# Input projection moved to a dense 560-column token layout, with the copies that restore the padded layout

A Trainium2 kernel in raw Bass, reviewed for correctness before it was run.

## The reference

~~~python
import math
import jax, jax.numpy as jnp
from jax import lax
import numpy as np
D_MODEL = 1024
BATCH = 1
SEQ = 512
DEPTH = 1
DEC_BATCH = 1
DEC_SEQ = 32
PAST_LEN = 1024
CHUNK = 64
N_META = 16
CONV_CH = 512
CONV_WIDTH = 31
SB_HEADS = 8
SB_HEAD_DIM = 64
SB_WIDTH = SB_HEADS * SB_HEAD_DIM
MIX_WIDTH = CONV_CH + SB_WIDTH
IN_WIDTH = 2 * CONV_CH + 3 * SB_WIDTH
Q_BLOCK = 128
N_GROUPS = 4
EXPERTS_PER_GROUP = 8
N_EXPERTS = N_GROUPS * EXPERTS_PER_GROUP
TOP_K = 2
D_EXPERT = 256
EPS = 1e-6
kernel_name = 'hymba_conformer_stickbreak_hmoe_stream'
def rmsnorm(x, g):
    xf = x.astype(jnp.float32)
    y = xf * lax.rsqrt(jnp.mean(xf * xf, axis=-1, keepdims=True) + EPS)
    return (y * g.astype(jnp.float32)).astype(x.dtype)
def layernorm(x, g, b):
    xf = x.astype(jnp.float32)
    mu = jnp.mean(xf, axis=-1, keepdims=True)
    var = jnp.mean(jnp.square(xf - mu), axis=-1, keepdims=True)
    y = (xf - mu) * lax.rsqrt(var + EPS)
    return (y * g.astype(jnp.float32) + b.astype(jnp.float32)).astype(x.dtype)
def causal_dwconv(u_hist, w, b):
    y = lax.conv_general_dilated(u_hist, w[:, None, :], window_strides=(1,), padding='VALID',
                                 dimension_numbers=('NWC', 'WIO', 'NWC'),
                                 feature_group_count=CONV_CH)
    return y + b
def sb_block(q, k, v, q_start):
    scale = 1.0 / math.sqrt(SB_HEAD_DIM)
    z = jnp.einsum('bqhd,bkhd->bhqk', q.astype(jnp.float32), k.astype(jnp.float32)) * scale
    t = q_start + jnp.arange(q.shape[1])
    s = jnp.arange(k.shape[1])
    vis = s[None, :] < t[:, None]
    log_keep = jnp.where(vis, jax.nn.log_sigmoid(-z), 0.0)
    later = lax.cumsum(log_keep, axis=3, reverse=True) - log_keep
    w = jnp.where(vis, jnp.exp(jax.nn.log_sigmoid(z) + later), 0.0)
    return jnp.einsum('bhqk,bkhd->bqhd', w, v.astype(jnp.float32))
def stick_breaking(q, k, v, q_start):
    tq = q.shape[1]
    outs = []
    for s0 in range(0, tq, Q_BLOCK):
        s1 = min(s0 + Q_BLOCK, tq)
        n_keys = q_start + s1
        outs.append(sb_block(q[:, s0:s1], k[:, :n_keys], v[:, :n_keys], q_start + s0))
    return jnp.concatenate(outs, axis=1)
def head_rmsnorm(o, g):
    y = o * lax.rsqrt(jnp.mean(o * o, axis=-1, keepdims=True) + EPS)
    b, t = o.shape[0], o.shape[1]
    return y.reshape(b, t, SB_WIDTH) * g.astype(jnp.float32)
def hier_moe(h, w_rg, b_rg, w_re, b_re, w_e_in, w_e_out):
    b, t, d = h.shape
    hf = h.reshape(b * t, d)
    lg = (hf @ w_rg).astype(jnp.float32) + b_rg.astype(jnp.float32)
    p_g = jax.nn.softmax(lg, axis=-1)
    g_sel = jnp.argmax(lg, axis=-1)
    p_g_sel = jnp.max(p_g, axis=-1, keepdims=True)
    le = ((hf @ w_re).astype(jnp.float32) + b_re.astype(jnp.float32)).reshape(-1, N_GROUPS, EXPERTS_PER_GROUP)
    le_sel = jnp.einsum('nge,ng->ne', le, jax.nn.one_hot(g_sel, N_GROUPS, dtype=jnp.float32))
    p_e = jax.nn.softmax(le_sel, axis=-1)
    top_p, top_i = lax.top_k(p_e, TOP_K)
    top_p = top_p / jnp.sum(top_p, axis=-1, keepdims=True)
    expert_id = g_sel[:, None] * EXPERTS_PER_GROUP + top_i
    gates = jnp.sum(jax.nn.one_hot(expert_id, N_EXPERTS, dtype=jnp.float32)
                    * (p_g_sel * top_p)[..., None], axis=1)
    out = jnp.zeros((b * t, d), jnp.float32)
    for e in range(N_EXPERTS):
        gu = hf @ w_e_in[e]
        act = jax.nn.silu(gu[:, :D_EXPERT]) * gu[:, D_EXPERT:]
        out = out + gates[:, e:e + 1] * (act @ w_e_out[e]).astype(jnp.float32)
    return out.astype(h.dtype).reshape(b, t, d)
def layer(x, conv_hist, k_past, v_past, p):
    (g_mix, w_in, conv_w, conv_b, ln_g, ln_b, g_sb, w_out,
     g_ffn, w_rg, b_rg, w_re, b_re, w_e_in, w_e_out) = p
    b, t, _ = x.shape
    h = rmsnorm(x, g_mix)
    proj = h @ w_in
    a_val, a_gate, q, k, v = jnp.split(
        proj, [CONV_CH, 2 * CONV_CH, 2 * CONV_CH + SB_WIDTH, 2 * CONV_CH + 2 * SB_WIDTH], axis=-1)
    u = a_val * jax.nn.sigmoid(a_gate)
    u_hist = jnp.concatenate([conv_hist, u], axis=1)
    a_out = jax.nn.silu(layernorm(causal_dwconv(u_hist, conv_w, conv_b), ln_g, ln_b))
    q = q.reshape(b, t, SB_HEADS, SB_HEAD_DIM)
    k = k.reshape(b, t, SB_HEADS, SB_HEAD_DIM)
    v = v.reshape(b, t, SB_HEADS, SB_HEAD_DIM)
    if k_past is None:
        k_all, v_all, q_start = k, v, 0
    else:
        k_all = jnp.concatenate([k_past, k], axis=1)
        v_all = jnp.concatenate([v_past, v], axis=1)
        q_start = k_past.shape[1]
    b_out = head_rmsnorm(stick_breaking(q, k_all, v_all, q_start), g_sb).astype(x.dtype)
    x = x + jnp.concatenate([a_out, b_out], axis=-1) @ w_out
    x = x + hier_moe(rmsnorm(x, g_ffn), w_rg, b_rg, w_re, b_re, w_e_in, w_e_out)
    return x, k, v, u_hist[:, -(CONV_WIDTH - 1):]
def setup_inputs(seed: int = 0) -> dict:
    key = jax.random.key(seed)
    ks = jax.random.split(key, 24)
    f32 = jnp.float32
    nrm = lambda k, shape, s: jax.random.normal(k, shape, f32) * s
    return {
        'x_prompt': nrm(ks[0], (BATCH, SEQ, D_MODEL), 1.0),
        'x_sample': nrm(ks[1], (DEC_BATCH, DEC_SEQ, D_MODEL), 1.0),
        'cache_k': nrm(ks[2], (DEPTH, DEC_BATCH, PAST_LEN, SB_HEADS, SB_HEAD_DIM), 1.0),
        'cache_v': nrm(ks[3], (DEPTH, DEC_BATCH, PAST_LEN, SB_HEADS, SB_HEAD_DIM), 1.0),
        'cache_conv': nrm(ks[4], (DEPTH, DEC_BATCH, CONV_WIDTH - 1, CONV_CH), 0.5),
        'meta_tokens': nrm(ks[5], (N_META, D_MODEL), 1.0),
        'g_mix': 1.0 + nrm(ks[6], (DEPTH, D_MODEL), 0.02),
        'w_in': nrm(ks[7], (DEPTH, D_MODEL, IN_WIDTH), D_MODEL ** -0.5),
        'conv_w': nrm(ks[8], (DEPTH, CONV_WIDTH, CONV_CH), CONV_WIDTH ** -0.5),
        'conv_b': nrm(ks[9], (DEPTH, CONV_CH), 0.02),
        'conv_ln_g': 1.0 + nrm(ks[10], (DEPTH, CONV_CH), 0.02),
        'conv_ln_b': nrm(ks[11], (DEPTH, CONV_CH), 0.02),
        'g_sb': 1.0 + nrm(ks[12], (DEPTH, SB_WIDTH), 0.02),
        'w_out': nrm(ks[13], (DEPTH, MIX_WIDTH, D_MODEL), MIX_WIDTH ** -0.5),
        'g_ffn': 1.0 + nrm(ks[14], (DEPTH, D_MODEL), 0.02),
        'w_router_group': nrm(ks[15], (DEPTH, D_MODEL, N_GROUPS), D_MODEL ** -0.5),
        'b_router_group': nrm(ks[16], (DEPTH, N_GROUPS), 0.01),
        'w_router_expert': nrm(ks[17], (DEPTH, D_MODEL, N_EXPERTS), D_MODEL ** -0.5),
        'b_router_expert': nrm(ks[18], (DEPTH, N_EXPERTS), 0.01),
        'w_expert_in': nrm(ks[19], (DEPTH, N_EXPERTS, D_MODEL, 2 * D_EXPERT), D_MODEL ** -0.5),
        'w_expert_out': nrm(ks[20], (DEPTH, N_EXPERTS, D_EXPERT, D_MODEL), D_EXPERT ** -0.5),
        'g_final': 1.0 + nrm(ks[21], (D_MODEL,), 0.02),
    }
def reference(x_prompt, x_sample, cache_k, cache_v, cache_conv, meta_tokens,
              g_mix, w_in, conv_w, conv_b, conv_ln_g, conv_ln_b, g_sb, w_out,
              g_ffn, w_router_group, b_router_group, w_router_expert, b_router_expert,
              w_expert_in, w_expert_out, g_final):
    meta = jnp.broadcast_to(meta_tokens[None].astype(x_prompt.dtype), (x_prompt.shape[0], N_META, D_MODEL))
    xp = jnp.concatenate([meta, x_prompt], axis=1)
    xs = x_sample
    kp_l, vp_l, cp_l, ks_l, vs_l, cs_l = [], [], [], [], [], []
    for l in range(DEPTH):
        p = (g_mix[l], w_in[l], conv_w[l], conv_b[l], conv_ln_g[l], conv_ln_b[l], g_sb[l], w_out[l],
             g_ffn[l], w_router_group[l], b_router_group[l], w_router_expert[l], b_router_expert[l],
             w_expert_in[l], w_expert_out[l])
        zero_hist = jnp.zeros((xp.shape[0], CONV_WIDTH - 1, CONV_CH), xp.dtype)
        xp, kp, vp, cp = layer(xp, zero_hist, None, None, p)
        xs, ksn, vsn, csn = layer(xs, cache_conv[l], cache_k[l], cache_v[l], p)
        kp_l.append(kp); vp_l.append(vp); cp_l.append(cp)
        ks_l.append(ksn); vs_l.append(vsn); cs_l.append(csn)
    y_prompt = rmsnorm(xp, g_final)[:, N_META:]
    y_sample = rmsnorm(xs, g_final)
    new_k_prompt = jnp.stack(kp_l)
    new_v_prompt = jnp.stack(vp_l)
    new_conv_prompt = jnp.stack(cp_l)
    new_k_sample = jnp.stack(ks_l)
    new_v_sample = jnp.stack(vs_l)
    new_conv_sample = jnp.stack(cs_l)
    return (y_prompt, y_sample, new_k_prompt, new_v_prompt, new_conv_prompt,
            new_k_sample, new_v_sample, new_conv_sample)
_drawn_inputs = setup_inputs
def setup_inputs(seed=0):
    import zlib
    import numpy as np
    out = dict(_drawn_inputs(seed))
    spreads = {}
    factors = {'conv_ln_b': 3.663,
     'g_ffn': 2.726,
     'b_router_group': 8.0,
     'b_router_expert': 4.091,
     'g_final': 2.749}
    for name, (base, spread) in spreads.items():
        noise = np.random.default_rng([zlib.crc32(name.encode()), seed]).standard_normal(out[name].shape)
        drawn = base * np.exp(spread * noise) if base else spread * noise
        out[name] = __import__('jax').numpy.asarray(drawn.astype(out[name].dtype))
    for name, factor in factors.items():
        out[name] = (out[name] * factor).astype(out[name].dtype)
    return out
~~~

## The kernel before

This version passed the check below.

Parts that the change does not touch are left out, as marked.

~~~python
from contextlib import ExitStack
import concourse.bass as bass
from concourse import mybir
ALU = mybir.AluOpType
ACT = mybir.ActivationFunctionType
AX = mybir.AxisListType
F32 = mybir.dt.float32
F32R = mybir.dt.float32r
BF16 = mybir.dt.bfloat16
I32 = mybir.dt.int32
U32 = mybir.dt.uint32
P = 128
D = 1024
KD = D // P
CC = 512
NI = CC // P
HEADS, HD = 8, 64
META, SEQ, TS, PAST = 16, 512, 32, 1024
TP = META + SEQ
S0 = TP + 16
COLS = S0 + TS
HALF = COLS // 2
ROWS = [P, P, P, P, COLS - 4 * P]
NC = len(ROWS)
TAPS = 31
HIST = TAPS - 1
UW = HIST + TP + HIST + TS
US = HIST + TP
EPS = 1e-6
NEG = -1.0e30
NG, EPG, NE, FE = 4, 8, 32, 256
TILE = 64
NTILE = COLS // TILE
BIGF = 65536.0
PAIRS = NE // 2
RING = 3
WI_SLOTS, WO_SLOTS, ROW_BUFS = 7, 7, 1
HALVED = 2
TAPS_EARLY = (10, 13, 13, 9, 9, 9, 9, 9, 13)
WV_PARTS = 4
ROUNDED_AT = {1: 1, 2: 2, 0: 3, 3: 4, 4: 5}
TAPS_STEP = (1, 2, 2, 1, 2, 2, 1, 2, 2, 1, 3, 2, 2, 1, 2, 1, 2, 2, 0, 0, 0, 0, 3)
MEAN_AT = 26
LAG = 4
WSLOTS = 6
WARM = 12
HSLOTS = 3
MORE_TURNED, MORE_XT, MORE_GU, MORE_SIL, MORE_ACT, MORE_ACT_TURNED, MORE_ACT_T, MORE_ROWS, MORE_SCALED = range(1, 10)
MORE = MORE_SCALED
def build(nc, x_prompt, x_sample, cache_k, cache_v, cache_conv, meta, g_mix, w_in, conv_w, conv_b,
          ln_g, ln_b, g_sb, w_out, g_ffn, w_rg, b_rg, w_re, b_re, w_ei, w_eo, g_fin,
          y_p, y_s, nk_p, nv_p, ncv_p, nk_s, nv_s, ncv_s):
    with ExitStack() as ctx:
        def sb(name, shape, dt=F32):
            return ctx.enter_context(nc.sbuf_tensor(name, shape, dt))
        def sem(name):
            return ctx.enter_context(nc.semaphore(name))
        ps = ctx.enter_context(nc.psum_tensor("ps", [P, 8, 512], F32))
        x = sb("x", [P, NC, D])
        def sb_rounded(name, cols):
            with nc.sbuf_tensor(name, [P, cols], F32R) as t:
# ... lines 62 to 68 left out
        lowf = low[:, :]
        ht = lowf[:, 0:4608].rearrange("p (k t) -> p k t", k=KD)
        qk = lowf[:, 4608:9216].rearrange("p (k t) -> p k t", k=KD)
        vflat = lowf[:, 9216:11776]
# ... lines 73 to 96 left out
        wout = cw[:, :].rearrange("p (k n) -> p k n", k=8)
        def part(lo, n):
            return big[:, lo:lo + n]
        win = [part(s * 1024, 1024).rearrange("p (k n) -> p k n", k=KD) for s in range(WSLOTS)]
# ... lines 101 to 120 left out
        sq1 = part(14336, D)
        def two(lo):
            return part(lo, 1024).rearrange("p (a t) -> p a t", a=2)
        za = [two(1024 * b) for b in range(2)]
# ... lines 125 to 159 left out
        GU_BANK = (2, 3, 7)
# ... lines 161 to 167 left out
        fill = cw[:, 0:576]
        def late(lo, n):
            return cw[:, 2048 + lo:2048 + lo + n]
        def early(lo, n):
            return rest[:, 1672 + lo:1672 + lo + n]
        lg = vflat[:, 2336:2336 + NC * 36].rearrange("p (c n) -> p c n", c=NC)
# ... lines 174 to 211 left out
        h2_dram = nc.dram_tensor("h2_dram", (COLS, D), F32, kind="Internal").ap()
        tab_dram = nc.dram_tensor("tab_dram", (COLS * NE, 4), F32, kind="Internal").ap()
        y_dram = nc.dram_tensor("y_dram", (2 * COLS, D), F32, kind="Internal").ap()
# ... lines 215 to 337 left out
        N_CONST = 16
        EARLY_CONST = 9
# ... lines 340 to 358 left out
        NS = len(steps)
# ... lines 360 to 364 left out
        NQ = len(order)
# ... lines 366 to 369 left out
        NORM_AT = (few_end + 6, few_end + 9, few_end + 13)
        assert all(NORM_AT[i] >= pair_end[i] + 4 for i in range(3)) and NORM_AT[2] == NQ + 1
        SUM_BANK = (1, 1, 1, 0)
        CK_AT = {0: 2, 1: 3, 3: 4, 4: 5, 6: 6, 7: 7}
        CK_BANK = (0, 1, 3, 7, 3, 7, 3, 7)
        for q, n in CK_AT.items():
            assert all(p["q"] > q + 1 for p in few if p["unit"] == 0 and not p["own"] and p["b"] == 7 - n)
        KO_AT = {0: 10, 1: 13, 2: 13, 3: 19, 4: 21}
        KO_BANK = (3, 7, 3, 3, 7)
        KO_COPIED = {0: 9, 1: 12, 2: 13, 3: 18, 4: 19}
# ... lines 380 to 411 left out
        def _(sp):
# ... lines 413 to 415 left out
            for r, g in enumerate((g_mix, conv_b, ln_g, ln_b, g_sb)):
                lo = 0 if r == 0 else 8 + 4 * (r - 1)
                k = 8 if r == 0 else 4
                sp.dma_start(vecrow[lo:lo + k, :], g[0].rearrange("(k n) -> k n", k=k)).then_inc(vec_loaded, 16)
            w3 = w_in[0].rearrange("(k p) n -> p k n", p=P)
            def load_x(c):
                lo = P * c - META
                sp.dma_start(x[:, c, :], xp[lo:lo + P]).then_inc(x_loaded[c], 16)
            for part4 in range(WV_PARTS):
                sp.dma_start(wv[:, 2 * part4:2 * part4 + 2, :], w3[:, 2 * part4:2 * part4 + 2, 4 * CC:5 * CC]).then_inc(wv_loaded[part4], 16)
# ... lines 426 to 432 left out
            sp.dma_start(convrow[0:TAPS, :], conv_w[0]).then_inc(convw_loaded, 16)
            sp.dma_start(histrow[0:HIST, :], cache_conv[0, 0]).then_inc(hist_loaded, 16)
            starts = []
            for i in range(NI):
# ... lines 437 to 439 left out
            for j, lo in enumerate(starts):
                if j >= WSLOTS:
                    sp.wait_ge(proj_done, j - WSLOTS + 1)
                sp.dma_start(win[j % WSLOTS], w3[:, :, lo:lo + P]).then_inc(win_loaded[j % WSLOTS], 16)
                if j >= 16 - 9:
                    r = j - (16 - 9)
# ... lines 446 to 455 left out
            sp.wait_ge(v_ready, NC + 1)
            sp.dma_start(nv_p[0, 0, 512:TP].rearrange("t h d -> t (h d)"), v[0:16, 4, :]).then_inc(small_stored, 16)
            sp.dma_start(nv_s[0, 0].rearrange("t h d -> t (h d)"), v[32:64, 4, :]).then_inc(small_stored, 16)
            def store_ko(c):
# ... lines 460 to 462 left out
                else:
                    sp.dma_start(nk_p[0, 0, 512:TP].rearrange("t h d -> t (h d)"), ko[c][0:16, :]).then_inc(ko_stored, 16)
                    sp.dma_start(nk_s[0, 0].rearrange("t h d -> t (h d)"), ko[c][32:64, :]).then_inc(ko_stored, 16)
            for c in range(3):
# ... lines 467 to 478 left out
            def store_small():
                sp.wait_ge(co_ready, 2)
                sp.dma_start(ncv_p[0, 0], co[0][0:HIST, :]).then_inc(small_stored, 16)
                sp.dma_start(ncv_s[0, 0], co[1][0:HIST, :]).then_inc(small_stored, 16)
            def load_wi(e):
                if e >= WI_SLOTS:
                    sp.wait_ge(gu_done, (e - WI_SLOTS) // 2 + 1)
                rows = w_ei[0, e].rearrange("(p k) n -> p k n", p=P)
                if e % WI_SLOTS == 5:
                    for ks, dst in wi5:
                        sp.dma_start(dst, rows[:, ks]).then_inc(wi_loaded[5], 16)
                else:
                    sp.dma_start(wi[e % WI_SLOTS], rows).then_inc(wi_loaded[e % WI_SLOTS], 16)
# ... lines 492 to 563 left out
            for c in range(NC):
                for k, dst in enumerate((y0[c], y1[c])):
                    lo = k * COLS + P * c
                    sp.dma_start(dst[0:ROWS[c], :], y_dram[lo:lo + ROWS[c], :]).then_inc(y_loaded[c], 16)
            for c in range(NC):
                sp.wait_ge(yo_ready, c + 1)
# ... lines 570 to 578 left out
        def _(pool):
            done = [0]
            def const(ins):
                done[0] += 1
                ins.then_inc(const_ready, 1)
            def settled():
                pool.wait_ge(const_ready, done[0])
# ... lines 586 to 618 left out
            for i in range(NI):
                pool.wait_ge(qk_done, 2 * i + 2)
                for r in range(2):
                    pool.tensor_copy(qpair[64 * r:64 * r + 64, :, i, 32 * r:32 * r + 32],
                                     qt[64 * r:64 * r + 64, i, 512:COLS].rearrange("p (a t) -> p a t", a=2)).then_inc(qpair_ready, 1)
            pool.wait_ge(z_ready, 1)
            pool.memset(headsum, 0.0).then_inc(pool_chain, 1)
            pool.wait_ge(pool_chain, 2)
            for r in (0, 64):
                pool.memset(headsum[r:r + 64, r:r + 64], -0.5 / HD).then_inc(pool_chain, 1)
            pool.wait_ge(pool_chain, 4)
            pool.memset(eps[:, :], EPS).then_inc(pool_chain, 1)
# ... lines 631 to 702 left out
            def gather(g):
# ... lines 704 to 708 left out
                pool.indirect_dma_start(
                    out=xg[b], out_offset=None, in_=h2_dram,
                    in_offset=bass.IndirectOffsetOnAxis(ap=idx[b].bitcast(U32), axis=0),
                    bounds_check=COLS - 1, oob_is_err=False).then_inc(gathered[b], 16)
            def gates(g):
                if g >= ROW_BUFS:
# ... lines 715 to 742 left out
            def more(n, e, t):
# ... lines 744 to 749 left out
                pool.indirect_dma_start(
                    out=xg[0][0:TILE], out_offset=None, in_=h2_dram,
                    in_offset=bass.IndirectOffsetOnAxis(ap=idx[0][0:TILE].bitcast(U32), axis=0),
                    bounds_check=COLS - 1, oob_is_err=False).then_inc(more_gathered, 16)
                pool.wait_ge(more_chain, n * MORE + MORE_SCALED)
                pool.sem_inc(pool_passed, 1)
# ... lines 756 to 782 left out
        def _(pe):
# ... lines 784 to 795 left out
            def values(c, between):
                w, cols = ROWS[c], slice(P * c, P * c + ROWS[c])
                if c >= 2:
                    pe.wait_ge(v_ready, c - 1 if c < 4 else c)
                if c == 0:
                    pe.wait_ge(ht_ready, 1)
                    for k in range(KD):
                        if k % 2 == 0:
                            pe.wait_ge(wv_loaded[k // 2], 16)
                        if k == 4:
                            between()
                        mm = pe.matmul(ps[:, 4, :], ht[:, k, cols], wv[:, k, :], start=k == 0, stop=k == KD - 1,
                                       skip_group_check=True)
                elif c < NC - 1:
                    pe.wait_ge(ht_hi_ready, ROUNDED_AT[c])
                    for m, (h, wts) in enumerate(((ht_hi, wv_hi), (ht_hi, wv_lo), (ht_lo, wv_hi))):
                        if m == 1:
                            between()
                        if m == 2:
                            pe.wait_ge(ht_lo_ready, ROUNDED_AT[c])
                        for k in range(KD):
                            if c == 1 and m < 2 and k % 2 == 0:
                                pe.wait_ge((w_hi_ready, w_lo_ready)[m], k // 2 + 1)
                            mm = pe.matmul(ps[:, 4 + c % 2, :], h[:, k, cols], wts[:, k, :],
                                           start=m == 0 and k == 0, stop=m == 2 and k == KD - 1, skip_group_check=True)
                else:
                    pe.wait_ge(ht_ready, c + 1)
                    for k in range(KD):
                        for n in range(2):
                            mm = pe.matmul(ps[w * n:w * n + w, 4 + n, 0:CC // 2], ht[:, k, cols],
                                           wv[:, k, CC // 2 * n:CC // 2 * n + CC // 2], start=k == 0, stop=k == KD - 1,
                                           skip_group_check=True)
                mm.then_inc(v_done, 1)
            def spare(n):
                for _ in range(n):
                    pe.matmul(ps[:, 6, 0:P], ident[:, :], ident[:, :], start=True, stop=True)
            spare(10)
            turn_input(0)
            spare(6)
            for c in range(NC - 1):
                values(c, lambda: turn_input(c + 1))
            pe.wait_ge(small_ready, 1)
            pe.wait_ge(convw_loaded, 16)
            for i in range(NI):
                mm = pe.transpose(ps[:, 7, 31 * i:31 * i + 31], convrow[0:TAPS, P * i:P * i + P], ident[0:TAPS, 0:TAPS])
            mm.then_inc(small_turned, 1)
            pe.wait_ge(hist_loaded, 16)
            for i in range(NI):
                mm = pe.transpose(ps[:, 6, 30 * i:30 * i + 30], histrow[0:HIST, P * i:P * i + P], ident[0:HIST, 0:HIST])
            mm.then_inc(small_turned, 1)
            values(NC - 1, None)
            def product(j, half, k, w, h, first, last):
                cols = slice(HALF * half, HALF * half + HALF)
                return pe.matmul(ps[:, proj_bank(j) + half, 0:HALF], w[:, k, :], h[:, k, cols], start=first, stop=last,
                                 skip_group_check=True)
            pe.wait_ge(ht_hi_ready, NC)
            pe.wait_ge(w_hi_ready, WV_PARTS + 1)
            for half in range(2):
                for k in range(KD):
                    product(0, half, k, w_hi[0], ht_hi, k == 0, False)
            pe.wait_ge(w_lo_ready, WV_PARTS + 1)
            for half in range(2):
                for k in range(KD):
                    product(0, half, k, w_lo[0], ht_hi, False, False)
            for half in range(2):
                pe.wait_ge(ht_lo_ready, NC if half else 3)
                for k in range(KD):
                    mm = product(0, half, k, w_hi[0], ht_lo, False, k == KD - 1)
            mm.then_inc(proj_done, 1)
            for j in range(1, 16):
                pe.wait_ge(w_hi_ready, WV_PARTS + j + 1)
                pe.wait_ge(w_lo_ready, WV_PARTS + j + 1)
                if j == 2:
                    pe.wait_ge(v_ready, NC + 1)
                elif j == 3:
                    pe.wait_ge(small_ready, 3)
                elif 4 <= j < 12 and j % 2 == 0:
                    pe.wait_ge(sig_done, (j - 4) // 2 + 1)
                elif 4 <= j < 12:
                    pe.wait_ge(u_done, (j - 5) // 2 + 1)
                elif j >= 12:
                    pe.wait_ge(qk_done, j - 11)
                for half in range(2):
                    for k in range(KD):
                        for m, (w, h) in enumerate(((w_hi[j % HSLOTS], ht_hi), (w_hi[j % HSLOTS], ht_lo), (w_lo[j % WSLOTS], ht_hi))):
                            mm = product(j, half, k, w, h, k == 0 and m == 0, k == KD - 1 and m == 2)
                mm.then_inc(proj_done, 1)
# ... lines 883 to 889 left out
            pe.wait_ge(ck_loaded, 16)
            pe.wait_ge(qk_done, 5)
            turn_ck(0)
            turn_ck(1)
            pe.wait_ge(qk_done, 8)
            def bank_free(q):
                if q < 3:
# ... lines 897 to 902 left out
            def scores(st):
# ... lines 904 to 907 left out
                if "pair" in st:
                    i, b = st["pair"], st["b"]
                    for a in range(2):
                        pe.matmul(ps[:, bank + a, 0:st["n"]], kt[64 * a:64 * a + 64, i, P * b:P * b + P],
                                  qt[64 * a:64 * a + 64, i, P * b:512], start=True, stop=True)
                    for a in range(2):
                        mm = pe.matmul(ps[:, bank + a, 0:P], identb[:, :], negb[:, :], start=False, stop=True,
# ... lines 915 to 1028 left out
            LATE = (4, 5, 6, 7, 0, 1, 2, 3)
            OUT_BANK = (4, 6, 2, 6, 2)
# ... lines 1031 to 1273 left out
            each_further_tile(pe, more, banks_free)
            def sum_in(c, n, lhs, rhs, first):
                w = ROWS[c]
                lo = w * n if w < P else 0
# ... lines 1278 to 1284 left out
            def rows_in(c):
# ... lines 1286 to 1292 left out
                mm.then_inc(res_done, 1)
            last = PAIRS - 1
            pe.wait_ge(xt_ready, PAIRS)
            residual_in(0)
            gate_up(last)
            residual_in(1)
            turn_act(last)
            down(last)
            residual_in(2)
            pe.wait_ge(places_ready, NC + 1)
# ... lines 1303 to 1310 left out
        def _(act):
            def square_sum(out, src, acc):
                return act.activation(out, src, ACT.Square, accum_out=acc)
            def sumsq_input(c):
                w = ROWS[c]
# ... lines 1316 to 1326 left out
                    act.copy(v[0:w, c, CC // 2 * n:CC // 2 * n + CC // 2], ps[w * n:w * n + w, 4 + n, 0:CC // 2]).then_inc(v_ready, 1)
            act.wait_ge(small_turned, 1)
            act.copy(vt[:, :], ps[:, 7, 0:24]).then_inc(small_ready, 1)
            def upper_wv(q):
                act.wait_ge(wv_loaded[q], 16)
                act.copy(wv_hi[:, 2 * q:2 * q + 2, :], wv[:, 2 * q:2 * q + 2, :]).then_inc(w_hi_ready, 1)
            def upper(j):
                act.wait_ge(win_loaded[j % WSLOTS], 16 * (j // WSLOTS + 1))
                if j >= HSLOTS:
                    act.wait_ge(proj_done, j - HSLOTS + 1)
                act.copy(w_hi[j % HSLOTS], win[j % WSLOTS]).then_inc(w_hi_ready, 1)
            sumsq_input(0)
            sumsq_input(1)
            upper_wv(0)
            upper_wv(1)
            sumsq_input(2)
            upper_wv(2)
            upper_wv(3)
            sumsq_input(3)
            sumsq_input(4)
            for c in range(HSLOTS):
                copy_v(c)
                upper(c)
            copy_v(3)
            act.wait_ge(small_turned, 2)
            act.copy(cwt[:, :, :], ps[:, 7, 0:NI * TAPS].rearrange("p (i j) -> p i j", i=NI)).then_inc(small_ready, 1)
            act.wait_ge(small_turned, 3)
            act.copy(u[:, :, US:US + HIST], ps[:, 6, 0:NI * HIST].rearrange("p (i j) -> p i j", i=NI)).then_inc(small_ready, 1)
            copy_v(4)
            def banks(j):
                return ps[:, proj_bank(j):proj_bank(j) + 2, 0:HALF]
            for i in range(NI):
                act.wait_ge(proj_done, 2 * i + 1)
                if i >= 2:
                    act.wait_ge(u_done, i - 1)
                act.activation(sgm[i % 2].rearrange("p (a t) -> p a t", a=2), banks(2 * i), ACT.Sigmoid).then_inc(sig_done, 1)
                upper(2 * i + HSLOTS)
                upper(2 * i + HSLOTS + 1)
            act.preload_act_table_set("natural_log_exp_and_others")
            for i in range(NI):
                act.wait_ge(proj_done, 9 + 2 * i)
                act.activation(kt[:, i, :].rearrange("p (a t) -> p a t", a=2), banks(8 + 2 * i), ACT.Copy).then_inc(qk_done, 1)
                if 8 + 2 * i + HSLOTS < 16:
                    upper(8 + 2 * i + HSLOTS)
                act.wait_ge(proj_done, 10 + 2 * i)
                act.activation(qt[:, i, :].rearrange("p (a t) -> p a t", a=2), banks(9 + 2 * i), ACT.Copy,
                               scale=HD ** -0.5).then_inc(qk_done, 1)
                if 9 + 2 * i + HSLOTS < 16:
                    upper(9 + 2 * i + HSLOTS)
            def copy_ck(n):
                b = 7 - n
                act.wait_ge(ck_turned, n + 1)
                act.copy(ckt[:, :, P * b:P * b + P], ps[:, CK_BANK[n], :].rearrange("p (i t) -> p i t", i=NI)).then_inc(ckt_ready[0], 1)
            copy_ck(0)
            def weights(st):
                s = st["s"]
                act.wait_ge(zr_ready, s + 1)
                if s >= 3:
                    act.wait_ge(av_done, s - 2)
                act.activation(of_step(wt[s % 3], st), scored(st), ACT.Exp).then_inc(w_ready, 1)
            def softplus_parts(st):
                s = st["s"]
                a = of_step(za[s % 2], st)
                act.wait_ge(z_ready, s + 1)
                if s >= 2:
                    act.wait_ge(el_ready, s - 1)
                act.activation(a, scored(st), ACT.Abs).then_inc(l_chain, 1)
                act.wait_ge(l_chain, 3 * s + 1)
                act.activation(a, a, ACT.Exp, scale=-1.0).then_inc(l_chain, 1)
                act.wait_ge(l_chain, 3 * s + 2)
                act.activation(a, a, ACT.Ln, bias=1.0).then_inc(l_chain, 1)
            def head_roots(i):
                r = orn[i % 2]
                if i == 0:
                    act.wait_ge(ko_stored, 16 * 6)
                act.wait_ge(osq_summed, i + 1)
                if i >= 1:
                    act.wait_ge(mixb_ready, i + 1)
                act.activation(r, ps[:, SUM_BANK[i], 0:512], ACT.Ln, scale=-2.0, bias=eps[:, :]).then_inc(orn_ready, 1)
                act.wait_ge(orn_ready, 3 * i + 1)
                act.activation(r, r, ACT.Exp, scale=-0.5).then_inc(orn_ready, 1)
                act.wait_ge(orn_ready, 3 * i + 2)
                act.square(orn2, r).then_inc(orn_ready, 1)
            def ln_roots():
                act.wait_ge(lnv_ready, 1)
                act.activation(lnr, lnv, ACT.Ln).then_inc(lnr_done, 1)
                act.wait_ge(lnr_done, 1)
                act.activation(lnr, lnr, ACT.Exp, scale=-0.5).then_inc(lnr_done, 1)
                act.wait_ge(lnr_done, 2)
                act.square(lnt, lnr).then_inc(lnr_done, 1)
# ... lines 1417 to 1428 left out
            for i in range(NI):
                act.wait_ge(norm_ready, i + 1)
                act.activation(mixt[:, i, :], yc[:, i, :], ACT.Silu, bias=vt[:, 16 + i:17 + i],
                               scale=vt[:, 12 + i:13 + i]).then_inc(mixa_ready, 1)
            def copy_h2t(c):
                w = ROWS[c]
# ... lines 1435 to 1471 left out
            def gated_rows(g):
# ... lines 1473 to 1477 left out
                act.activation((yg_end if g == PAIRS - 1 else yg[b]).rearrange("p (m n) -> p m n", m=2), ps[:, 4:6, :],
                               ACT.Copy, scale=gat[b]).then_inc(yg_ready, 1)
            for g in range(PAIRS - 1):
                silu(g)
                gated_rows(g)
            def more(n, e, t):
# ... lines 1484 to 1486 left out
                act.wait_ge(more_chain, n * MORE + MORE_ROWS)
                act.activation(yg[0][0:TILE].rearrange("p (m n) -> p m n", m=2), ps[0:TILE, 4:6, :], ACT.Copy,
                               scale=more_tab[:, 2:3]).then_inc(more_chain, 1)
            each_further_tile(act, more)
            silu(PAIRS - 1)
# ... lines 1492 to 1499 left out
        def _(dve):
            chain = [0]
            rooted = [0]
            def halves(t):
                return t.rearrange("p (a t) -> p a t", a=2)
            def link(ins):
                chain[0] += 1
                ins.then_inc(dve_chain, 1)
                dve.wait_ge(dve_chain, chain[0])
            def rstd(dst, src, scale):
                dve.tensor_scalar(dst, src, scale, EPS, ALU.mult, ALU.add).then_inc(var_ready, 1)
                rooted[0] += 1
                dve.wait_ge(rstd_ready, rooted[0])
            def scale_input(c):
                w = ROWS[c]
                dve.wait_ge(ssq_ready, c + 1)
                rstd(stat[0:w, 24 + c:25 + c], stat[0:w, c:c + 1], 1.0 / D)
                if c >= 2:
                    dve.wait_ge(h_turned, c - 1)
                dve.tensor_scalar(h1[c % 2][0:w, :], x[0:w, c, :], stat[0:w, 24 + c:25 + c], None,
                                  ALU.mult).then_inc(h_ready, 1)
            def copy_ht(c):
                w = ROWS[c]
                dve.wait_ge(h_turned, c + 1)
                pt = ps[:, 2 * (c % 2):2 * (c % 2) + 2, :].rearrange("p b (k t) -> p (b k) t", t=P)
                dve.tensor_tensor(ht[:, :, P * c:P * c + w], pt[:, :, 0:w],
                                  vt[:, 0:KD].unsqueeze(2).broadcast_to([P, KD, w]), ALU.mult).then_inc(ht_ready, 1)
            scale_input(0)
            dve.wait_ge(small_ready, 1)
            def high_part(c):
                cols = slice(P * c, P * c + ROWS[c])
                dve.wait_ge(ht_ready, c + 1)
                dve.tensor_copy(ht_hi[:, :, cols], ht[:, :, cols]).then_inc(ht_hi_ready, 1)
            def low_part(c):
                cols = slice(P * c, P * c + ROWS[c])
                dve.wait_ge(ht_hi_ready, ROUNDED_AT[c])
                if c in (0, NC - 1):
                    dve.wait_ge(v_done, c + 1)
                dve.tensor_tensor(ht_lo[:, :, cols], ht[:, :, cols], ht_hi[:, :, cols].bitcast(F32), ALU.subtract).then_inc(ht_lo_ready, 1)
            def lower_wv(q):
                dve.wait_ge(w_hi_ready, q + 1)
                dve.tensor_tensor(wv_lo[:, 2 * q:2 * q + 2, :], wv[:, 2 * q:2 * q + 2, :],
                                  wv_hi[:, 2 * q:2 * q + 2, :].bitcast(F32), ALU.subtract).then_inc(w_lo_ready, 1)
            copy_ht(0)
            scale_input(1)
            lower_wv(0)
            scale_input(2)
            lower_wv(1)
            copy_ht(1)
            high_part(1)
            lower_wv(2)
            lower_wv(3)
            low_part(1)
            scale_input(3)
            copy_ht(2)
            high_part(2)
            low_part(2)
            scale_input(4)
            high_part(0)
            low_part(0)
            copy_ht(3)
            high_part(3)
            low_part(3)
            copy_ht(4)
            high_part(4)
            def lower(j):
                dve.wait_ge(w_hi_ready, WV_PARTS + j + 1)
                dve.tensor_tensor(w_lo[j % WSLOTS], win[j % WSLOTS], w_hi[j % HSLOTS].bitcast(F32), ALU.subtract).then_inc(w_lo_ready, 1)
            CW = UW - HIST
            taps_left, tapped, last_tap = [TAPS] * NI, [0] * NI, [None]
            def tap(units):
                others = [i for i in range(units) if taps_left[i] and i != last_tap[0]]
                if not others and not taps_left[last_tap[0] or 0]:
                    return
                i = max(others, key=lambda i: taps_left[i]) if others else last_tap[0] or 0
                j = TAPS - taps_left[i]
                if j == 0:
                    ins = dve.tensor_scalar(conv[:, i, :], u[:, i, 0:CW], cwt[:, i, 0:1], None, ALU.mult)
                else:
                    dve.wait_ge(dve_chain, tapped[i])
                    ins = dve.scalar_tensor_tensor(conv[:, i, :], u[:, i, j:j + CW], cwt[:, i, j:j + 1],
                                                   conv[:, i, :], ALU.mult, ALU.add)
                chain[0] += 1
                ins.then_inc(dve_chain, 1)
                tapped[i], last_tap[0] = chain[0], i
                taps_left[i] -= 1
                if j == TAPS - 1:
                    dve.wait_ge(dve_chain, tapped[i])
                    for dst, src in ((yc[:, i, 0:TP], conv[:, i, 0:TP]), (yc[:, i, S0:COLS], conv[:, i, US:US + TS])):
                        dve.tensor_scalar(dst, src, vt[:, 8 + i:9 + i], None, ALU.add).then_inc(yc_ready, 1)
            for j in range(HSLOTS):
                lower(j)
            low_part(4)
            dve.wait_ge(small_ready, 3)
            lower(3)
            early = list(TAPS_EARLY)
            for i in range(NI):
                dve.wait_ge(proj_done, 2 * i + 2)
                dve.wait_ge(sig_done, i + 1)
                b, sg = proj_bank(2 * i + 1), sgm[i % 2]
                dve.tensor_tensor(u[:, i, HIST:HIST + HALF], ps[:, b, 0:HALF], sg[:, 0:HALF], ALU.mult).then_inc(conv_done, 1)
                dve.tensor_tensor(u[:, i, HIST + HALF:HIST + TP], ps[:, b + 1, 0:TP - HALF], sg[:, HALF:TP], ALU.mult).then_inc(conv_done, 1)
                dve.tensor_tensor(u[:, i, UW - TS:UW], ps[:, b + 1, S0 - HALF:HALF], sg[:, S0:COLS], ALU.mult).then_inc(u_done, 1)
                lower(2 * i + 4)
                dve.wait_ge(conv_done, 2 * i + 2)
                dve.wait_ge(u_done, i + 1)
                for _ in range(early.pop(0)):
                    tap(i + 1)
                lower(2 * i + 5)
            for j in range(12, 16):
                for _ in range(early.pop(0)):
                    tap(NI)
                lower(j)
            for _ in range(early.pop(0)):
                tap(NI)
            def deviation(i):
                if i == 0:
                    dve.wait_ge(mean_done, 1)
                    dve.wait_ge(yc_ready, 2 * NI)
                bank = order[MEAN_AT]["bank"]
                dve.scalar_tensor_tensor(halves(yc[:, i, :]), ps[:, bank:bank + 2, 0:HALF], 1.0 / CC,
                                         halves(yc[:, i, :]), ALU.mult, ALU.add).then_inc(dev_ready, 1)
            def deviation_square(i):
                if i == 0:
                    dve.wait_ge(dev_ready, NI)
                dve.tensor_tensor(lnsq[:, i, :], yc[:, i, :], yc[:, i, :], ALU.mult).then_inc(devsq_ready, 1)
            def first_sum():
                dve.wait_ge(yc_ready, 2 * NI)
                dve.tensor_tensor(lnt, yc[:, 0, :], yc[:, 1, :], ALU.add).then_inc(ln_summed, 1)
            def variances():
                dve.wait_ge(var_done, 1)
                dve.tensor_scalar(halves(lnv), ps[:, 6:8, 0:HALF], -1.0 / CC, EPS, ALU.mult, ALU.add).then_inc(lnv_ready, 1)
            def refine():
                dve.wait_ge(lnr_done, 3)
# ... lines 1634 to 1656 left out
            def few_out():
# ... lines 1658 to 1660 left out
                link(dve.tensor_tensor(otsq, ot, ot, ALU.mult))
                link(dve.tensor_reduce(stat_o, otsq.rearrange("p (f d) -> p f d", d=HD), AX.X, ALU.add))
                dve.tensor_scalar(stat_o, stat_o, 1.0 / HD, EPS, ALU.mult, ALU.add).then_inc(var_ready, 1)
            def few_normed():
                rooted[0] += 1
                dve.wait_ge(rstd_ready, rooted[0])
                o4 = ot.rearrange("p (f d) -> p f d", d=HD)
                dve.tensor_tensor(o4, o4, stat_o.unsqueeze(2).broadcast_to([P, 4, HD]), ALU.mult).then_inc(onorm_ready, 1)
            def few_in():
                dve.wait_ge(o_turned, 1)
                for unit in range(2):
                    lo = 512 + 32 * (1 - unit)
                    ins = dve.tensor_tensor(mixt[:, NI:2 * NI, lo:lo + 32],
                                            ps[:, order[MEAN_AT]["bank"] + unit, 320:320 + P].rearrange("p (i t) -> p i t", i=NI),
                                            vt[:, 20:24].unsqueeze(2).broadcast_to([P, NI, 32]), ALU.mult)
                ins.then_inc(mixb_ready, 1)
            def heads_normed(i):
                r, m = orn[i % 2], mixt[:, NI + i, 0:512]
# ... lines 1679 to 1686 left out
            def copy_co(b):
                dve.wait_ge(co_turned, b + 1)
                dve.wait_ge(ko_stored, 16 * 6)
                dve.tensor_copy(co[b][0:HIST, :], ps[0:HIST, b, :]).then_inc(co_ready, 1)
            def copy_ck(n):
                b = 7 - n
# ... lines 1693 to 1743 left out
            def residual(c):
# ... lines 1745 to 1749 left out
                else:
                    for n in range(2):
                        cols = slice(512 * n, 512 * n + 512)
                        dve.tensor_tensor(x[0:w, c, cols], x[0:w, c, cols], ps[w * n:w * n + w, 2 + n, :], ALU.add).then_inc(x2_ready, 1)
            def normed_h2(c):
                w = ROWS[c]
# ... lines 1756 to 1796 left out
            def place_at(c):
# ... lines 1798 to 1806 left out
                else:
                    t = tmp[0:w, 0:2 * NE].rearrange("p (k e) -> p k e", k=2)
                    link(dve.tensor_tensor(t, pos.unsqueeze(1).broadcast_to([w, 2, NE]), pick[c][0:w], ALU.mult))
                    ins = dve.tensor_reduce(at[0:w, c, :], t, AX.X, ALU.add)
                ins.then_inc(at_ready, 1)
                dve.wait_ge(at_ready, c + 1)
            def places(c):
# ... lines 1814 to 1852 left out
            places(4)
            dve.tensor_tensor(c3(gex), lg[:, :, 0:NG], wide(gmax, NG), ALU.subtract).then_inc(gsub_ready, 1)
            m1, m2 = top8[:, :, 0], top8[:, :, 1]
            gsum, esum, t0, e2, pg, p1, p2 = (sm[:, 5 * k:5 * k + 5] for k in range(7))
            g12 = sm[:, 40:40 + 2 * NC].rearrange("p (c k) -> p c k", c=NC)
            dve.tensor_tensor(e2, m2, m1, ALU.subtract).then_inc(gsub_ready, 1)
            dve.tensor_tensor(c3(ex), lg[:, :, NG:NG + NE], m1.unsqueeze(2).broadcast_to([P, NC, NE]), ALU.subtract).then_inc(gsub_ready, 1)
            dve.wait_ge(tab_summed, 1)
            sums2 = ps[:, 6, 0:2 * PAIRS].rearrange("p (f g) -> p g f", f=2)
# ... lines 1862 to 1930 left out
            dve.wait_ge(y_done, PAIRS - 2)
            dve.tensor_tensor(pick15, tokens, tab[:, PAIRS - 1, 0:1].broadcast_to([P, COLS]), ALU.is_equal).then_inc(places_ready, 1)
            gate_times_up(PAIRS - 1)
            copy_act_t(PAIRS - 1)
# ... lines 1935 to 1938 left out
            def add_experts(c):
# ... lines 1940 to 1945 left out
                for n in range(2):
                    cols = slice(512 * n, 512 * n + 512)
                    ins = dve.tensor_tensor(x[0:w, c, cols], y0[c][0:w, cols], ps[w * n:w * n + w, range(8)[sum_banks[c]][n], :], ALU.add)
                ins.then_inc(sum_ready, 1)
            def mean_square(c):
                w = ROWS[c]
# ... lines 1952 to 1980 left out
_INS = ['x_prompt', 'x_sample', 'cache_k', 'cache_v', 'cache_conv', 'meta_tokens', 'g_mix', 'w_in',
        'conv_w', 'conv_b', 'conv_ln_g', 'conv_ln_b', 'g_sb', 'w_out', 'g_ffn', 'w_router_group',
        'b_router_group', 'w_router_expert', 'b_router_expert', 'w_expert_in', 'w_expert_out', 'g_final']
_OUTS = [(1, SEQ, D), (1, TS, D), (1, 1, TP, HEADS, HD), (1, 1, TP, HEADS, HD), (1, 1, HIST, CC),
         (1, 1, TS, HEADS, HD), (1, 1, TS, HEADS, HD), (1, 1, HIST, CC)]
def kernel(**inputs):
# ... lines 1987 to 1992 left out
    for name in _INS:
        a = _np.ascontiguousarray(inputs[name])
        arrays[f"in_{name}"] = a
        args.append(nc.dram_tensor(f"in_{name}", a.shape, _mybir.dt.from_np(a.dtype), kind="ExternalInput").ap())
    for i, shape in enumerate(_OUTS):
        args.append(nc.dram_tensor(f"out_{i}", shape, _mybir.dt.float32, kind="ExternalOutput").ap())
# ... lines 1999 to 2002 left out
~~~

## The change

The rounded halves of the normalised input, `ht_hi` and `ht_lo`, now drop the 16 padding columns between prompt and sample. Each of the 16 projection products then runs over two halves of 280 columns instead of 288. The sample columns are packed when the last chunk is rounded. ScalarE spreads K and Q back to the padded layout with three copies each, and the gated convolution input is read straight from the dense banks.

~~~diff
--- before.py
+++ after.py
@@ -19,8 +19,10 @@
 TP = META + SEQ
 S0 = TP + 16
 COLS = S0 + TS
 HALF = COLS // 2
+DENSE = TP + TS
+PROJ = DENSE // 2
 ROWS = [P, P, P, P, COLS - 4 * P]
 NC = len(ROWS)
 TAPS = 31
 HIST = TAPS - 1
@@ -844,10 +846,10 @@
                 mm = pe.transpose(ps[:, 6, 30 * i:30 * i + 30], histrow[0:HIST, P * i:P * i + P], ident[0:HIST, 0:HIST])
             mm.then_inc(small_turned, 1)
             values(NC - 1, None)
             def product(j, half, k, w, h, first, last):
-                cols = slice(HALF * half, HALF * half + HALF)
-                return pe.matmul(ps[:, proj_bank(j) + half, 0:HALF], w[:, k, :], h[:, k, cols], start=first, stop=last,
+                cols = slice(PROJ * half, PROJ * half + PROJ)
+                return pe.matmul(ps[:, proj_bank(j) + half, 0:PROJ], w[:, k, :], h[:, k, cols], start=first, stop=last,
                                  skip_group_check=True)
             pe.wait_ge(ht_hi_ready, NC)
             pe.wait_ge(w_hi_ready, WV_PARTS + 1)
             for half in range(2):
@@ -1353,25 +1355,30 @@
             act.wait_ge(small_turned, 3)
             act.copy(u[:, :, US:US + HIST], ps[:, 6, 0:NI * HIST].rearrange("p (i j) -> p i j", i=NI)).then_inc(small_ready, 1)
             copy_v(4)
             def banks(j):
-                return ps[:, proj_bank(j):proj_bank(j) + 2, 0:HALF]
+                return ps[:, proj_bank(j):proj_bank(j) + 2, 0:PROJ]
+            def copy_padded(dst, j, scale):
+                b = proj_bank(j)
+                for lo, n, src in ((0, PROJ, ps[:, b, 0:PROJ]), (PROJ, S0 - PROJ, ps[:, b + 1, 0:S0 - PROJ]),
+                                   (S0, TS, ps[:, b + 1, TP - PROJ:PROJ])):
+                    ins = act.activation(dst[:, lo:lo + n], src, ACT.Copy, scale=scale)
+                ins.then_inc(qk_done, 1)
             for i in range(NI):
                 act.wait_ge(proj_done, 2 * i + 1)
                 if i >= 2:
                     act.wait_ge(u_done, i - 1)
-                act.activation(sgm[i % 2].rearrange("p (a t) -> p a t", a=2), banks(2 * i), ACT.Sigmoid).then_inc(sig_done, 1)
+                act.activation(sgm[i % 2][:, 0:DENSE].rearrange("p (a t) -> p a t", a=2), banks(2 * i), ACT.Sigmoid).then_inc(sig_done, 1)
                 upper(2 * i + HSLOTS)
                 upper(2 * i + HSLOTS + 1)
             act.preload_act_table_set("natural_log_exp_and_others")
             for i in range(NI):
                 act.wait_ge(proj_done, 9 + 2 * i)
-                act.activation(kt[:, i, :].rearrange("p (a t) -> p a t", a=2), banks(8 + 2 * i), ACT.Copy).then_inc(qk_done, 1)
+                copy_padded(kt[:, i, :], 8 + 2 * i, 1.0)
                 if 8 + 2 * i + HSLOTS < 16:
                     upper(8 + 2 * i + HSLOTS)
                 act.wait_ge(proj_done, 10 + 2 * i)
-                act.activation(qt[:, i, :].rearrange("p (a t) -> p a t", a=2), banks(9 + 2 * i), ACT.Copy,
-                               scale=HD ** -0.5).then_inc(qk_done, 1)
+                copy_padded(qt[:, i, :], 9 + 2 * i, HD ** -0.5)
                 if 9 + 2 * i + HSLOTS < 16:
                     upper(9 + 2 * i + HSLOTS)
             def copy_ck(n):
                 b = 7 - n
@@ -1528,15 +1535,24 @@
             dve.wait_ge(small_ready, 1)
             def high_part(c):
                 cols = slice(P * c, P * c + ROWS[c])
                 dve.wait_ge(ht_ready, c + 1)
-                dve.tensor_copy(ht_hi[:, :, cols], ht[:, :, cols]).then_inc(ht_hi_ready, 1)
+                if c < NC - 1:
+                    dve.tensor_copy(ht_hi[:, :, cols], ht[:, :, cols]).then_inc(ht_hi_ready, 1)
+                    return
+                dve.tensor_copy(ht_hi[:, :, P * c:TP], ht[:, :, P * c:TP])
+                dve.tensor_copy(ht_hi[:, :, TP:DENSE], ht[:, :, S0:COLS]).then_inc(ht_hi_ready, 1)
             def low_part(c):
                 cols = slice(P * c, P * c + ROWS[c])
                 dve.wait_ge(ht_hi_ready, ROUNDED_AT[c])
                 if c in (0, NC - 1):
                     dve.wait_ge(v_done, c + 1)
-                dve.tensor_tensor(ht_lo[:, :, cols], ht[:, :, cols], ht_hi[:, :, cols].bitcast(F32), ALU.subtract).then_inc(ht_lo_ready, 1)
+                if c < NC - 1:
+                    dve.tensor_tensor(ht_lo[:, :, cols], ht[:, :, cols], ht_hi[:, :, cols].bitcast(F32), ALU.subtract).then_inc(ht_lo_ready, 1)
+                    return
+                for lo, n, src in ((P * c, TP - P * c, P * c), (TP, 16, S0), (TP + 16, 16, S0 + 16)):
+                    ins = dve.tensor_tensor(ht_lo[:, :, lo:lo + n], ht[:, :, src:src + n], ht_hi[:, :, lo:lo + n].bitcast(F32), ALU.subtract)
+                ins.then_inc(ht_lo_ready, 1)
             def lower_wv(q):
                 dve.wait_ge(w_hi_ready, q + 1)
                 dve.tensor_tensor(wv_lo[:, 2 * q:2 * q + 2, :], wv[:, 2 * q:2 * q + 2, :],
                                   wv_hi[:, 2 * q:2 * q + 2, :].bitcast(F32), ALU.subtract).then_inc(w_lo_ready, 1)
@@ -1596,11 +1612,11 @@
             for i in range(NI):
                 dve.wait_ge(proj_done, 2 * i + 2)
                 dve.wait_ge(sig_done, i + 1)
                 b, sg = proj_bank(2 * i + 1), sgm[i % 2]
-                dve.tensor_tensor(u[:, i, HIST:HIST + HALF], ps[:, b, 0:HALF], sg[:, 0:HALF], ALU.mult).then_inc(conv_done, 1)
-                dve.tensor_tensor(u[:, i, HIST + HALF:HIST + TP], ps[:, b + 1, 0:TP - HALF], sg[:, HALF:TP], ALU.mult).then_inc(conv_done, 1)
-                dve.tensor_tensor(u[:, i, UW - TS:UW], ps[:, b + 1, S0 - HALF:HALF], sg[:, S0:COLS], ALU.mult).then_inc(u_done, 1)
+                dve.tensor_tensor(u[:, i, HIST:HIST + PROJ], ps[:, b, 0:PROJ], sg[:, 0:PROJ], ALU.mult).then_inc(conv_done, 1)
+                dve.tensor_tensor(u[:, i, HIST + PROJ:HIST + TP], ps[:, b + 1, 0:TP - PROJ], sg[:, PROJ:TP], ALU.mult).then_inc(conv_done, 1)
+                dve.tensor_tensor(u[:, i, UW - TS:UW], ps[:, b + 1, TP - PROJ:PROJ], sg[:, TP:DENSE], ALU.mult).then_inc(u_done, 1)
                 lower(2 * i + 4)
                 dve.wait_ge(conv_done, 2 * i + 2)
                 dve.wait_ge(u_done, i + 1)
                 for _ in range(early.pop(0)):
~~~

## The check

The check is the build for the chip, then a run in the instruction-level simulator with its race detector on. The run must end, and the outputs must be finite and agree with the reference within bounds. The ways it can end:

A. it passes
B. a data race: two accesses to the same memory (SBUF, PSUM or DRAM) that nothing orders, a PSUM bank conflict among them
C. a semaphore race: a wait that different increments can meet, or an increment or clear that is not ordered with a wait and can change what the wait sees
D. deadlock or hang: instructions wait on each other for ever, whether the build finds the cycle, the simulator stops, or the run times out
E. NaN or inf turns up in an output or on the way
F. wrong values: finite, but they differ from the reference by more than the check allows
G. a read of memory that was never written or still holds another tile's data, or an access out of bounds
H. the build refuses the kernel: no space, an operand or instruction that the hardware rules do not allow, or a check of the builder such as low-precision accumulation
I. the chip stops the program with an error

## The review, before the run

The sizes are TP = 528, S0 = 544, COLS = 576, DENSE = 560 and PROJ = 280. Dense columns 0..527 are the prompt and 528..559 the sample.

**In-place packing in `low_part(4)` (least trust).** The `v_done` wait for exactly the chunks whose raw `ht` the PE reads suggests that `ht_lo` shares memory with `ht`.
- The pieces are (512, 16, 512), (528, 16, 544) and (544, 16, 560). Each writes `ht_lo[lo:lo+16]` from `ht[src:src+16]`.
- No piece partly overlaps its own source. The first is exactly in place and the other two are disjoint from theirs.
- Piece 3 writes 544..559, which piece 2 reads. That is write-after-read on one in-order engine, with no semaphore between them.
- The earlier read enters the pipe before the later write, so the values are right. What remains is whether the race detector wants a wait here.
- No piece reads bytes that an earlier piece wrote, so there is no read-after-write.

**`high_part(4)`.**
- The copies are 512..527 to itself and 544..575 to 528..559. Both come after `dve.wait_ge(ht_ready, c + 1)`.
- Only the second increments `ht_hi_ready`. `few_in` already signals two VectorE writes by the last one.
- The count still reaches 5, which matches `ROUNDED_AT[4]` and the PE's `ht_hi_ready, NC`.

**PE against the overwrite.** `values(NC - 1)` reads padded raw `ht` 512..575. `low_part(4)` waits for `v_done` 5, which comes from that call.

**`product`.**
- Half 0 reads columns 0..279, inside chunks 0 to 2. The low parts run in the order 1, 2, 0, 3, 4, so `ht_lo_ready` 3 covers them.
- Half 1 waits for 5. Columns 280..559 are all written in both tensors.
- `ht_hi` 560..575 stays unwritten, and no shown code reads it.
- 280 fp32 columns fit one bank.

**K and Q copies.**
- `copy_padded` writes 0..279 from bank b, 280..543 from bank b+1 at 0..263, and 544..575 from bank b+1 at 248..279.
- These cover all 576 columns without overlap. Dense 528..559 lands on 544..575.
- `qk_done` rises once per tensor, on the last of three in-order ScalarE reads. The total stays 8, and PE bank reuse (`qk_done, j - 11`) and the pool's `2 * i + 2` still hold.

**Padding contents.**
- K and Q columns 528..543 now hold copies of the first 16 sample tokens instead of the projection of padding.
- Real prompt-tail queries are 512..527, so the strict causal mask hides these later keys. The mask was needed before too, since an unmasked zero score would have added -ln 2 to the running sum.
- The score plus -1e30 rounds to -1e30 either way.
- Padding queries give finite rows. `ko` stores rows 0..15 and 32..63 only. `qpair` reads 512..575, all written.
- If padding rows are routed, expert occupancy can change, but the further-tile loop handles counts above one tile.

**Gate and convolution input.**
- `sgm` is written for 0..559 as two halves of 280.
- The readers use 0..279, 280..527 and 528..559, against bank columns 0..279, 0..247 and 248..279. The output lengths 280, 248 and 32 match.
- `conv_done` and `u_done` counts are unchanged. ScalarE rewrites `sgm[i % 2]` only after `u_done` i-1.

**PSUM.** Columns 280..287 are no longer written by the projection, and its readers were all moved to 280. The layernorm code still uses HALF, but on banks that its own matmuls fill.

**Operand rules and numerics.** All starts are element-aligned, and no VectorE instruction takes two PSUM inputs. Each real column gets the same three products in the same order.

Chances: A 0.76, B 0.12, C 0.01, D 0.02, E 0.01, F 0.04, G 0.02, H 0.02, I 0.00.

Forecast: A

## The result

The version failed with a data race.

~~~text
RaceCondition: Single-core race (core 0)
WRITE(low_r) without proper synchronization with prior op READ(low) which is DVE instruction #34, but this WRITE is only synchronized with DVE instructions through #29.
Prior Instruction I-4492 : DVE TensorTensor out=[dt.float32r@low_r_set+528:[[8704, 128], [576, 8], [1, 16]]] in=[dt.float32@low_set+544:[[14256, 128], [576, 8], [1, 16]], dt.float32@cw_r_set+528:[[7680, 128], [576, 8], [1, 16]]] op=AluOpType.subtract 
Current Instruction I-4493 : DVE TensorTensor out=[dt.float32r@low_r_set+544:[[8704, 128], [576, 8], [1, 16]]] in=[dt.float32@low_set+560:[[14256, 128], [576, 8], [1, 16]], dt.float32@cw_r_set+544:[[7680, 128], [576, 8], [1, 16]]] op=AluOpType.subtract  update:S[ht_lo_ready]++1
~~~

## The repair

A later version passed the same check. Against the failing version:

~~~diff
--- before.py
+++ after.py
@@ -1545,18 +1545,20 @@
                 cols = slice(P * c, P * c + ROWS[c])
                 dve.wait_ge(ht_hi_ready, ROUNDED_AT[c])
                 if c in (0, NC - 1):
                     dve.wait_ge(v_done, c + 1)
                 if c < NC - 1:
                     dve.tensor_tensor(ht_lo[:, :, cols], ht[:, :, cols], ht_hi[:, :, cols].bitcast(F32), ALU.subtract).then_inc(ht_lo_ready, 1)
                     return
                 for lo, n, src in ((P * c, TP - P * c, P * c), (TP, 16, S0), (TP + 16, 16, S0 + 16)):
                     ins = dve.tensor_tensor(ht_lo[:, :, lo:lo + n], ht[:, :, src:src + n], ht_hi[:, :, lo:lo + n].bitcast(F32), ALU.subtract)
+                    if lo < TP + 16:
+                        link(ins)
                 ins.then_inc(ht_lo_ready, 1)
             def lower_wv(q):
                 dve.wait_ge(w_hi_ready, q + 1)
                 dve.tensor_tensor(wv_lo[:, 2 * q:2 * q + 2, :], wv[:, 2 * q:2 * q + 2, :],
                                   wv_hi[:, 2 * q:2 * q + 2, :].bitcast(F32), ALU.subtract).then_inc(w_lo_ready, 1)
             copy_ht(0)
             scale_input(1)
             lower_wv(0)
             scale_input(2)
~~~

## Why

**The fault.** It lies in `low_part(NC - 1)`, in the loop `for lo, n, src in ((P * c, TP - P * c, P * c), (TP, 16, S0), (TP + 16, 16, S0 + 16))`. With P * c = 512, TP = 528 and S0 = 544, the three VectorE subtractions are:

| piece | writes `ht_lo` | reads `ht` |
|---|---|---|
| 1 | 512..527 | 512..527 |
| 2 | 528..543 | 544..559 |
| 3 | 544..559 | 560..575 |

`ht_lo` lies over `ht`. The tool reports a write to `low_r` at +544 against a read of `low` at +544, each with eight blocks of 16 columns and a step of 576. Piece 3 therefore overwrites exactly the columns that piece 2 reads. The loop has no wait, and only the last piece carries an increment.

The old code did the chunk in one instruction, and each element was written where it was read. The packing shifts the sample columns down by 16. A single 32-column move would overlap its own source, and splitting it in two moved that overlap between two instructions.

**The numbers in the message.** No lines are left out between `scale_input(0)` and `low_part(4)`, so the VectorE instructions can be counted from one. `scale_input` issues two and each other helper one, until `high_part(4)`:
- `copy_ht(4)` is #27.
- `high_part(4)` is #28 and #29.
- `lower(0)` to `lower(2)` are #30 to #32.
- The three pieces are #33, #34 and #35.

The read named in the message, #34, is piece 2, and the write is piece 3. The limit "#29" is the second copy of `high_part(4)`, which raises `ht_hi_ready` to 5. `dve.wait_ge(ht_hi_ready, ROUNDED_AT[c])` waits for that value. The wait for `v_done` 5 covers less, because the PE's `values(NC - 1)` itself waits for `ht_ready` 5, which is #27. Nothing later orders #34 before #35, and the detector did not take VectorE's program order as an order between them.

**The repair.** `if lo < TP + 16:` with `link(ins)` applies to pieces 1 and 2 (lo = 512 and 528). `link` adds one to `dve_chain` when the instruction completes and makes VectorE wait for that count.
- The link after piece 2 removes the race. Piece 3 cannot start until piece 2 has finished reading.
- The link after piece 1 answers no overlap seen here, since neither later piece touches columns 512..527. A version with only the second link was not run.
- The third piece keeps `ht_lo_ready` as its only increment, so that count still reaches 5.
- `link` and `tap` both count with `chain[0]`, so the two extra increments keep later `dve_chain` waits in step.

This is a real ordering, not merely a way to quiet the detector.

**Unrelated lines.** The repair leaves `product`, `copy_padded`, `high_part`, the sigmoid and the `u` reads unchanged, and the repaired version passed the whole check. The dense layout, the restored padding and the moved PSUM readers were therefore not at fault. The two copies in `high_part(4)` write disjoint columns of another tensor (`cw_r` in the message) and need no wait between them.

**Not settled.** The failing run stopped at the race, so it does not show whether its values would have been right.

## On a chip

Nothing shown settles it. The VectorE page measures stale data for a same-engine read after write with no semaphore, and gives no measurement for a write after a read between two instructions. Both pieces read and write in one direction on one in-order queue, so piece 2's reads probably stay ahead of piece 3's writes, but that is inference and no run shows it.

## The review in hindsight

The review found the exact spot, inferred the aliasing from the `v_done` wait, and wrote "Piece 3 writes 544..559, which piece 2 reads. That is write-after-read on one in-order engine, with no semaphore between them." It then gave B 0.12 and forecast A.

The sentence "The earlier read enters the pipe before the later write, so the values are right." argues about values, which no run here settles, while the check also runs a race detector. What went wrong is the weight given to the remaining question, "whether the race detector wants a wait here": it was left open with a small chance although no printed code line closed it.

The printed code pointed to an answer. `link` exists to make VectorE wait for its own last instruction. `low_part` waits on `ht_hi_ready`, which VectorE itself increments. The pool waits on `pool_chain` between its own writes to `headsum`. `softplus_parts` waits on `l_chain` between ScalarE steps on one buffer. At each of these overlaps the kernel pays for same-engine order with a semaphore, and the new loop had none between its pieces.

The review used `few_in` as a precedent for `high_part(4)`, whose writes are disjoint, and there it was sound. It says nothing about one instruction overwriting what another reads. The repaired run passed, which agrees with the rest of the review on layout, counts and padding.

## What to carry to other kernels

When one instruction is split into several over aliased or in-place buffers, list the byte ranges each piece reads and writes and compare every pair, write after read included. In a hand-synchronised kernel checked by this race detector, an overlap between one VectorE instruction's write and what another VectorE instruction reads or writes needs an order by completion, even if program order would make the values come out right. A compacting move in place deserves this most, because each piece's destination can be an earlier piece's source.
